# A change to a kernel

A Trainium2 kernel in Tile for eight cores. Each change is traced through the code before it is run; then its result is given, and at the end why.

## The inputs

From the reference program:

~~~python
D_MODEL = 1024
BATCH = 1
SEQ = 1024
DEPTH = 1
CTX_LEN = 256
GRID_W = 64
ATTN_HEADS = 4
ATTN_HEAD_DIM = 64
ATTN_V_DIM = 2 * ATTN_HEAD_DIM
ATTN_QK_W = ATTN_HEADS * 2 * ATTN_HEAD_DIM
ATTN_V_W = ATTN_HEADS * ATTN_V_DIM
CONV_W = 512
CONV_K = 3
MIX_W = ATTN_V_W + CONV_W
PROJ_W = 2 * ATTN_QK_W + ATTN_V_W + 3 * CONV_W
Q_BLOCK = 128
ROPE_BASE = 10000.0
ROT_AXIS = ATTN_HEAD_DIM // 2
N_EXPERTS = 16
CAP_FACTOR = 2
D_EXPERT = 1024
EPS = 1e-6
kernel_name = "hybrid_diffattn_shortconv_ecmoe_dit"
_drawn_inputs = setup_float32
def setup_float32(seed: int = 0) -> dict:
    key = jax.random.key(0)
    ks = jax.random.split(key, 24)
    f32 = jnp.float32
    nrm = lambda k, shape, s: jax.random.normal(k, shape, f32) * s
    gain = lambda k: 1.0 + 0.05 * jax.random.normal(k, (DEPTH, D_MODEL), f32)
    return {
        "x": nrm(ks[0], (BATCH, SEQ, D_MODEL), 1.0),
        "c": nrm(ks[1], (BATCH, D_MODEL), 1.0),
        "ctx": nrm(ks[2], (BATCH, CTX_LEN, D_MODEL), 1.0),
        "c_ctx": nrm(ks[3], (D_MODEL,), 1.0),
        "w_ada": nrm(ks[4], (DEPTH, D_MODEL, 6 * D_MODEL), 0.5 * D_MODEL ** -0.5),
        "b_ada": nrm(ks[5], (DEPTH, 6 * D_MODEL), 0.01),
        "norm_pre_mix": gain(ks[6]),
        "norm_post_mix": gain(ks[7]),
        "norm_pre_ffn": gain(ks[8]),
        "norm_post_ffn": gain(ks[9]),
        "w_in": nrm(ks[10], (DEPTH, D_MODEL, PROJ_W), D_MODEL ** -0.5),
        "conv_w": nrm(ks[11], (DEPTH, CONV_K, CONV_W), CONV_K ** -0.5),
        "lambda_q1": nrm(ks[12], (DEPTH, ATTN_HEAD_DIM), 0.1),
        "lambda_k1": nrm(ks[13], (DEPTH, ATTN_HEAD_DIM), 0.1),
        "lambda_q2": nrm(ks[14], (DEPTH, ATTN_HEAD_DIM), 0.1),
        "lambda_k2": nrm(ks[15], (DEPTH, ATTN_HEAD_DIM), 0.1),
        "subln_g": 1.0 + 0.05 * jax.random.normal(ks[16], (DEPTH, ATTN_V_DIM), f32),
        "w_out": nrm(ks[17], (DEPTH, MIX_W, D_MODEL), MIX_W ** -0.5),
        "w_router": nrm(ks[18], (DEPTH, D_MODEL, N_EXPERTS), D_MODEL ** -0.5),
        "w_gate": nrm(ks[19], (DEPTH, N_EXPERTS, D_MODEL, D_EXPERT), D_MODEL ** -0.5),
        "w_up": nrm(ks[20], (DEPTH, N_EXPERTS, D_MODEL, D_EXPERT), D_MODEL ** -0.5),
        "w_down": nrm(ks[21], (DEPTH, N_EXPERTS, D_EXPERT, D_MODEL), D_EXPERT ** -0.5),
    }
def setup_float32(seed=0):
    import zlib
    import numpy as np
    out = dict(_drawn_inputs(seed))
    spreads = {}
    factors = {'norm_post_ffn': 3.813,
     'lambda_q1': 2.726,
     'lambda_q2': 8.0,
     'lambda_k2': 3.059,
     'subln_g': 3.413}
    for name, (base, spread) in spreads.items():
        noise = np.random.default_rng([zlib.crc32(name.encode()), seed]).standard_normal(out[name].shape)
        drawn = base * np.exp(spread * noise) if base else spread * noise
        out[name] = __import__('jax').numpy.asarray(drawn.astype(out[name].dtype))
    for name, factor in factors.items():
        out[name] = (out[name] * factor).astype(out[name].dtype)
    return out
def setup_inputs():
    return {k: jnp.asarray(v).astype(jnp.bfloat16) for k, v in setup_float32(0).items()}
~~~

## The kernel

This version passes the check below.

~~~python
import math
import numpy as np
from concourse import mybir, bass
dt = mybir.dt
AX = mybir.AxisListType.X
ALU = mybir.AluOpType
AF = mybir.ActivationFunctionType
BF, FH, F32 = dt.bfloat16, dt.float16, dt.float32
M8 = ("core_a", "core_b", "hbm")
M4 = ("core_a", "core_b")
EPS = 1e-6
def input_shard_spec():
    return {
        "w_gate": (None, M8, None, None),
        "w_up": (None, M8, None, None),
        "w_down": (None, M8, None, None),
        "w_ada": (None, None, M8),
        "b_ada": (None, M8),
        "conv_w": (None, None, M4),
    }
def _consts():
    p = np.arange(128)
    ident = np.eye(128)
    R = np.zeros((128, 128))
    for m in range(128):
        b = m % 64
        blk = b // 16
        src, sg = (m + 16, -1.0) if blk in (0, 2) else (m - 16, 1.0)
        R[src, m] = sg
    tri = (p[:, None] < p[None, :]).astype(np.float64)
    ones = np.ones((128, 128))
    iota = np.tile(np.arange(128) - 1000.0, (128, 1))
    mask = np.zeros((128, 4))
    for q in range(128):
        if q % 64 < 4:
            mask[q, q % 64] = 1.0
    c16 = np.concatenate([ident, R, tri, ones, iota, mask, np.tile(np.array([0.0, 1.0, 1.0, 0.0]), (128, 1))], 1).astype(np.float16)
    rows = 16
    row = np.repeat(np.arange(rows), 64).astype(np.float64)
    col = np.tile(np.arange(64), rows).astype(np.float64)
    inv = 10000.0 ** (-np.arange(0, 32, 2) / 32.0)
    ar = row[:, None] * inv[None]
    ac = col[:, None] * inv[None]
    ang = np.concatenate([ar, ar, ac, ac], -1)
    cs = np.stack([np.cos(ang), np.sin(ang)], 0).transpose(0, 2, 1)
    cs = np.concatenate([cs, cs], 1).transpose(1, 0, 2)
    E = np.zeros((48, 16, 128))
    for j in range(3):
        for e in range(16):
            E[j * 16 + e, e, :] = 1.0
    return (c16, np.ascontiguousarray(cs).astype(np.float16), E.reshape(48, 2048).astype(np.float16))
def kernel(tc, ins, outs):
    nc = tc.nc
    out = outs[0]
    G = [list(range(8))]
    V, S, P, T, D = nc.vector, nc.scalar, nc.gpsimd, nc.tensor, nc.sync
    c16_np, cs_np, e48_np = _consts()
    c16_d = nc.inline_tensor(c16_np, name="cst16")
    cs_d = nc.inline_tensor(cs_np, name="cstrope")
    e48_d = nc.inline_tensor(e48_np, name="cste48")
    def after(late, early):
        tc.add_manual_dep(late.ins, early.ins.name, mybir.DependencyInfo(mybir.DependencyClass.Sync, mybir.DependencyReason.DATA),
                          reason="issue order")
    pid = nc.partition_id()
    h = pid // 2
    par = pid % 2
    with tc.sbuf_pool(name="sb", bufs=1) as sb, tc.sbuf_pool(name="wk", bufs=2) as wk, \
            tc.psum_pool(name="pa", bufs=2) as pa, tc.psum_pool(name="pb", bufs=2) as pb, \
            tc.psum_pool(name="pc", bufs=2) as pc:
        def A(name):
            return pa.tile([128, 1024], F32, name=name, tag="a")
        def B(name):
            return pb.tile([128, 512], F32, name=name, tag="b")
        def C(name):
            return pc.tile([128, 512], F32, name=name, tag="c")
        vec = sb.tile([32, 128], BF, name="vec")
        V.memset(vec[:], 0.0)
        s2t = sb.tile([128, 8192], BF, name="s2t", tag="s2")
        wada = s2t[:, 0:6144].rearrange("p (k n) -> p k n", k=8)
        xcT = s2t[:, 6144:8192].rearrange("p (k n) -> p k n", k=8)
        c16 = sb.tile([128, 648], FH, name="c16")
        S.preload_act_table_set("silu_and_others")
        S.dma_start(out=vec[0:8, :], in_=ins["c"][0, :].rearrange("(k p) -> k p", p=128))
        S.dma_start(out=vec[8:16, :], in_=ins["c_ctx"][:].rearrange("(k p) -> k p", p=128))
        S.dma_start(out=vec[16:22, :], in_=ins["b_ada"][0, :].rearrange("(k p) -> k p", p=128))
        S.dma_start(out=vec[22:30, :], in_=ins["norm_pre_mix"][0, :].rearrange("(k p) -> k p", p=128))
        D.dma_start(out=c16[:, 0:128], in_=c16_d[:, 0:128])
        wsrc = ins["w_ada"][0].rearrange("(k p) n -> p k n", p=128)
        for k in range(0, 4, 2):
            D.dma_start(out=wada[:, k:k + 2], in_=wsrc[:, k:k + 2])
        xown = sb.tile([128, 1024], BF, name="xown")
        D.dma_start(out=xown[:], in_=ins["x"][0, bass.ds(pid * 128, 128), :])
        for k in range(4, 8, 2):
            D.dma_start(out=wada[:, k:k + 2], in_=wsrc[:, k:k + 2])
        vecb = sb.tile([32, 128], BF, name="vecb")
        P.memset(vecb[:], 0.0)
        def load_vecb():
            D.dma_start(out=vecb[0:8, :], in_=ins["norm_pre_ffn"][0, :].rearrange("(k p) -> k p", p=128))
            D.dma_start(out=vecb[8:9, :], in_=ins["subln_g"][:, :])
            D.dma_start(out=vecb[9:17, :], in_=ins["norm_post_mix"][0, :].rearrange("(k p) -> k p", p=128))
            D.dma_start(out=vecb[17:25, :], in_=ins["norm_post_ffn"][0, :].rearrange("(k p) -> k p", p=128))
            D.dma_start(out=vecb[25:28, :], in_=ins["conv_w"][0, :, :])
        lam4 = sb.tile([128, 4, 64], BF, name="lam4")
        xn = sb.tile([128, 10, 1024], BF, name="xn", tag="s1")
        wraw = sb.tile([128, 8, 6, 128], BF, name="wraw", tag="s3")
        wi = ins["w_in"][0].rearrange("(k p) (s n) -> p k s n", p=128, n=512)
        def load_x(i):
            return D.dma_start(out=xn[:, i:i + 2], in_=ins["x"][0, i * 128:(i + 2) * 128, :].rearrange("(i p) d -> p i d", p=128))
        def load_w(s):
            return D.dma_start(out=wraw[:, :, s, :], in_=wi[:, :, s, bass.ds(h * 128, 128)])
        load_x(0)
        gated = [load_x(2)]
        load_w(1)
        load_w(0)
        load_x(4)
        load_x(6)
        cs = sb.tile([128, 2, 1088], FH, name="cs", tag="cmp")
        D.dma_start(out=cs[:, :, 0:1024], in_=cs_d[:, :, :])
        D.dma_start(out=c16[:, 128:256], in_=c16_d[:, 128:256])
        D.dma_start(out=xn[:, 8:10], in_=ins["ctx"][0].rearrange("(i p) d -> p i d", p=128))
        for s in (2, 4, 5, 3):
            load_w(s)
            if s == 2:
                D.dma_start(out=c16[:, 256:648], in_=c16_d[:, 256:648])
        load_vecb()
        for j, nme in enumerate(("lambda_q1", "lambda_k1", "lambda_q2", "lambda_k2")):
            D.dma_start(out=lam4[:, j, :], in_=ins[nme][0:1, :].broadcast_to([128, 64]))
        e48 = sb.tile([48, 256], FH, name="e48")
        D.dma_start(out=e48[:], in_=e48_d[:, bass.ds(pid * 256, 256)])
        wr = sb.tile([128, 8, 16], BF, name="wr")
        D.dma_start(out=wr[:], in_=ins["w_router"][0].rearrange("(k p) e -> p k e", p=128))
        wo = sb.tile([128, 8, 1024], BF, name="wo", tag="s7")
        for k in range(0, 8, 2):
            D.dma_start(out=wo[:, k:k + 2], in_=ins["w_out"][0].rearrange("(k p) n -> p k n", p=128)[:, k:k + 2])
        wg, wu, wd = [], [], []
        def load_experts(which, gate=None):
            for e in range(2):
                for lst, nm, tags in ((wg, "w_gate", (None, "s3")), (wu, "w_up", (None, "s4")), (wd, "w_down", ("s2", "s5"))):
                    if (nm + str(e) == "w_down1") != which:
                        continue
                    w_ = sb.tile([128, 8, 1024], BF, name=f"{nm}{e}", tag=tags[e] or f"{nm}{e}")
                    lst.append(w_)
                    for kk in range(0, 8, 2):
                        i_ = D.dma_start(out=w_[:, kk:kk + 2], in_=ins[nm][0, e, kk * 128:(kk + 2) * 128, :].rearrange("(k p) f -> p k f", p=128))
                        if len(chunks) >= 2:
                            after(i_, chunks[-2])
                        chunks.append(i_)
                        if gate is not None:
                            after(i_, gate)
        chunks = []
        ones_t = sb.tile([128, 128], FH, name="ones_t")
        P.memset(ones_t[:], 1.0)
        ident, Rm, tri, ones, iota, mask = (c16[:, 0:128], c16[:, 128:256], c16[:, 256:384], ones_t[:],
                                            c16[:, 512:640], c16[:, 640:644])
        identb = sb.tile([128, 128], BF, name="identb")
        V.tensor_copy(identb[:], ident)
        epst = sb.tile([128, 1], F32, name="epst")
        V.memset(epst[:], EPS)
        negones = sb.tile([128, 128], BF, name="negones")
        P.memset(negones[:], -1.0)
        onesb = sb.tile([128, 1], BF, name="onesb")
        P.memset(onesb[:], 1.0)
        def rms_rstd(dst, ssq, n, w=1):
            m = sb.tile([128, w], F32, name=f"ms{nc_[0]}")
            nc_[0] += 1
            S.activation(m[:], ssq, AF.Ln, bias=epst[:], scale=1.0 / n)
            return S.activation(dst, m[:], AF.Exp, scale=-0.5)
        nc_ = [0]
        def warm(n, rhs=None):
            pw = A("pw")
            for i in range(n):
                i_ = T.matmul(pw[:, 0:512], lhsT=identb[:], rhs=xn[:, 0, 0:512] if rhs is None else rhs, start=True, stop=True)
            return i_
        pv = B("pv")
        pvb = pv[:].bitcast(BF)[:, 0:16]
        T.transpose(pvb, vec[0:16, :], identb[0:16, 0:16])
        csil = sb.tile([128, 2, 8], FH, name="csil")
        i_silu = S.activation(csil[:].rearrange("p a b -> p (a b)"), pvb, AF.Silu)
        after(S.preload_act_table_set("natural_log_exp_and_others"), i_silu)
        pv2 = B("pv2")
        pv2b = pv2[:].bitcast(BF)[:, 0:32]
        T.transpose(pv2b, vec[:], identb[0:32, 0:32])
        cols = sb.tile([128, 64], F32, name="cols")
        V.tensor_copy(cols[:, 0:30], pv2b[:, 0:30])
        pm = B("pm")
        for k in range(8):
            for j in range(6):
                i_ = T.matmul(pm[:, 2 * j:2 * j + 2], lhsT=wada[:, k, j * 128:(j + 1) * 128], rhs=csil[:, :, k],
                              start=k == 0 and j == 0, stop=k == 7, skip_group_check=True)
                if k == 7 and j == 0:
                    for g_ in gated:
                        after(g_, i_)
        pay = sb.tile([128, 14], F32, name="pay")
        V.memset(pay[:, 13:14], 0.0)
        junk = sb.tile([128, 1024], BF, name="junk")
        S.activation(junk[:], xown[:], AF.Square, accum_out=pay[:, 12:13])
        V.tensor_tensor(pay[:, 0:12].rearrange("p (j v) -> p j v", v=2), pm[:, 0:12].rearrange("p (j v) -> p j v", v=2),
                        cols[:, 16:22].unsqueeze(2).broadcast_to([128, 6, 2]), op=ALU.add)
        modr = sb.tile([128, 8, 14], F32, name="modr")
        with tc.collective(replica_groups=G, shared_outs=[modr[:]], sems=1) as cc:
            inc = cc.remote_dma_broadcast_einops(modr[:], pay[:], remote_sem=cc.sems[0], repeat="R p f -> S p R f")
            cc.wait_inc(cc.sems[0], inc, acquire=[modr[:]])
        xT = sb.tile([128, 8, 1092], BF, name="xT", tag="s4")
        P.memset(xT[:, :, 0:1], 0.0)
        P.memset(xT[:, :, 1025:1092], 0.0)
        xps = {}
        def xpose(i):
            pt = B(f"xt{i}") if i % 2 == 0 or i > 7 else C(f"xt{i}")
            xps[i] = pt[:].bitcast(BF).rearrange("p (k t) -> p k t", k=8)
            for k in range(8):
                T.transpose(xps[i][:, k, :], xn[:, i, k * 128:(k + 1) * 128], identb[:])
        def xevac(i):
            dst = xT[:, :, 1 + i * 128:1 + (i + 1) * 128] if i < 8 else xcT[:, :, (i - 8) * 128:(i - 7) * 128]
            if i % 2 == 0:
                V.tensor_copy(dst, xps[i])
            else:
                S.copy(dst, xps[i])
        s5t = sb.tile([128, 8192], FH, name="s5t", tag="s5")
        wp = s5t[:, 0:6144].rearrange("p (s k n) -> p s k n", k=8, s=6)
        wc = s5t[:, 6144:8192].rearrange("p (s k n) -> p s k n", k=8, s=2)
        wr2 = wraw[:].rearrange("p k s n -> p s k n")
        def scale_w1(s, v=0, E=V):
            for k in range(8):
                dst = wp[:, s, k] if v == 0 else wc[:, s - 1, k]
                if E is S:
                    i_ = S.activation(dst, wr2[:, s, k], AF.Copy, scale=s1[:, k, v:v + 1])
                    if i_q:
                        after(i_, i_q[0])
                else:
                    i_ = E.tensor_scalar(dst, wr2[:, s, k], s1[:, k, v:v + 1], None, op0=ALU.mult)
                    if E is P:
                        if pscale:
                            after(i_, pscale[-1])
                        pscale.append(i_)
        pscale, i_q = [], []
        bias = sb.tile([128, 12], F32, name="bias")
        def bias_cols(secs):
            pbias = B("pbias")
            for s in secs:
                for k in range(8):
                    T.matmul(pbias[:, 2 * s:2 * s + 2], lhsT=wr2[:, s, k], rhs=shv[:, k, :],
                             start=s == secs[0] and k == 0, stop=k == 7, skip_group_check=True)
            lo, hi = 2 * min(secs), 2 * max(secs) + 2
            def done():
                V.tensor_copy(bias[:, lo:hi], pbias[:, lo:hi])
            return done
        def view(t_, off, w):
            return t_[:, bass.ds(off, 1024)].rearrange("p (c t) -> p c t", t=128)[:, :, 0:w]
        P0 = par * 64
        mod = sb.tile([128, 8, 12], F32, name="mod")
        mv = mod[:].rearrange("p r (j v) -> p (r j) v", v=2)
        ss = sb.tile([128, 10], F32, name="ss")
        rstd = sb.tile([128, 10], F32, name="rstd")
        s1 = sb.tile([128, 8, 2], F32, name="s1v")
        shv = sb.tile([128, 8, 2], FH, name="shv")
        shb = sb.tile([128, 2, 8, 128], FH, name="shb", tag="OT")
        drstd = sb.tile([128, 10, 128], FH, name="drstd", tag="ds2")
        rsb = sb.tile([128, 1348], FH, name="rsb", tag="hte0")
        csr = sb.tile([128, 2, 1088], FH, name="csr", tag="csr")
        P.memset(rsb[:, 0:1], 0.0)
        P.memset(rsb[:, 1025:1092], 0.0)
        P.memset(csr[:, :, 1024:1088], 0.0)
        P.memset(cs[:, :, 1024:1088], 0.0)
        kT = sb.tile([128, 1280], FH, name="kT", tag="kt")
        qT = sb.tile([128, 512], FH, name="qT")
        qf = qT[:]
        ab = sb.tile([128, 2, 1024], FH, name="ab", tag="t4y")
        abq = sb.tile([128, 2, 8, 64], FH, name="abq", tag="abq")
        btk = sb.tile([128, 2, 1024], FH, name="btk", tag="t4h")
        btq = sb.tile([128, 2, 8, 64], FH, name="btq", tag="sl0")
        def angles(hf):
            sl = slice(hf * 512, (hf + 1) * 512)
            for a_ in range(2):
                V.tensor_tensor(ab[:, a_, sl], pk[:, sl], csr[:, a_, sl], op=ALU.mult)
        def proj_k(hf):
            for k in range(8):
                T.matmul(pk[:, hf * 512:(hf + 1) * 512], lhsT=wp[:, 1, k], rhs=xT[:, k, 1 + hf * 512:1 + (hf + 1) * 512],
                         start=k == 0, stop=k == 7)
        def rotate(dst, bt, ab_):
            pr = C("pr")
            for n_, (l_, r_) in enumerate(((ident, bt[0]), (Rm, bt[1]), (ident, ab_[0]), (Rm, ab_[1]))):
                T.matmul(pr[:], lhsT=l_, rhs=r_, start=n_ == 0, stop=n_ == 3)
            return S.copy(dst, pr[:])
        ET = mybir.EngineType
        with tc.manual_schedule(engines={ET.PE, ET.Activation, ET.DVE}):
            xpose(0)
            xpose(1)
            xevac(0)
            xevac(1)
            V.tensor_copy(mod[:], modr[:, :, 0:12])
            rms_rstd(rstd[:, 0:8], modr[:, :, 12], 1024, 8)
            V.scalar_tensor_tensor(s1[:], mv[:, 8:16, :], 1.0, cols[:, 22:30].unsqueeze(2).broadcast_to([128, 8, 2]),
                                   op0=ALU.add, op1=ALU.mult)
            V.tensor_copy(shv[:], mv[:, 0:8, :])
            scale_w1(1)
            warm(3)
            xpose(2)
            xpose(3)
            warm(3)
            xevac(2)
            xevac(3)
            for i in range(8):
                V.tensor_scalar(drstd[:, i], ident, rstd[:, i:i + 1], None, op0=ALU.mult)
            xpose(4)
            xpose(5)
            px = A("px")
            for hf in range(2):
                T.matmul(px[:, hf * 512:(hf + 1) * 512], lhsT=ones,
                         rhs=drstd[:, hf * 4:(hf + 1) * 4].rearrange("p i t -> p (i t)"), start=True, stop=True)
            pk = A("pk")
            proj_k(0)
            xevac(4)
            xevac(5)
            S.copy(rsb[:, 1:1025], px[:])
            xpose(6)
            xpose(7)
            xevac(6)
            xevac(7)
            bias_done = bias_cols((0, 1))
            scale_w1(0, 0, P)
            for a_ in range(2):
                V.tensor_tensor(csr[:, a_, 0:1024], cs[:, a_, 0:1024], rsb[:, 1:1025], op=ALU.mult)
            proj_k(1)
            angles(0)
            bias_done()
            for i in range(2):
                S.activation(junk[:], xn[:, 8 + i], AF.Square, accum_out=ss[:, 8 + i:9 + i])
            rms_rstd(rstd[:, 8:10], ss[:, 8:10], 1024, 2)
            scale_w1(1, 1, S)
            pq = A("pq")
            pq3 = pq[:, 0:512].rearrange("p (c t) -> p c t", t=64)
            for k in range(8):
                T.matmul(pq3, lhsT=wp[:, 0, k], rhs=view(xT[:, k], P0 + 1, 64), start=k == 0, stop=k == 7)
            for a_ in range(2):
                V.tensor_scalar(btk[:, a_], cs[:, a_, 0:1024], bias[:, 2:3], None, op0=ALU.mult)
            rotate(kT[:, 0:512], (btk[:, 0, 0:512], btk[:, 1, 0:512]), (ab[:, 0, 0:512], ab[:, 1, 0:512]))
            angles(1)
            xpose(8)
            xpose(9)
            for a_ in range(2):
                V.tensor_scalar(btq[:, a_], view(cs[:, a_], P0, 64), bias[:, 0:1], None, op0=ALU.mult)
            rotate(kT[:, 512:1024], (btk[:, 0, 512:1024], btk[:, 1, 512:1024]), (ab[:, 0, 512:1024], ab[:, 1, 512:1024]))
            for a_ in range(2):
                V.tensor_tensor(abq[:, a_], pq3, view(csr[:, a_], P0, 64), op=ALU.mult)
            i_qr = rotate(qT[:], [btq[:, a_].rearrange("p c t -> p (c t)") for a_ in range(2)],
                   [abq[:, a_].rearrange("p c t -> p (c t)") for a_ in range(2)])
            xevac(8)
            xevac(9)
            for i in range(8, 10):
                V.tensor_scalar(drstd[:, i], ident, rstd[:, i:i + 1], None, op0=ALU.mult)
        i_q.append(i_qr)
        pvb_ = C("pvb")
        pvbb = pvb_[:].bitcast(BF)[:, 0:32]
        T.transpose(pvbb, vecb[:], identb[0:32, 0:32])
        V.tensor_copy(cols[:, 30:58], pvbb[:, 0:28])
        scale_w1(2, 0, P)
        for v_ in range(2):
            after(P.tensor_copy(shb[:, v_], shv[:, :, v_:v_ + 1].broadcast_to([128, 8, 128])), pscale[-1])
        pxc = C("pxc")
        T.matmul(pxc[:, 0:256], lhsT=ones, rhs=drstd[:, 8:10].rearrange("p i t -> p (i t)"), start=True, stop=True)
        S.copy(rsb[:, 1092:1348], pxc[:, 0:256])
        pkc = B("pkc")
        for k in range(8):
            T.matmul(pkc[:, 0:256], lhsT=wc[:, 0, k], rhs=xcT[:, k, :], start=k == 0, stop=k == 7)
        kc_ = sb.tile([128, 256], FH, name="kc", tag="wk3")
        V.tensor_tensor(kc_[:], pkc[:, 0:256], rsb[:, 1092:1348], op=ALU.mult)
        V.tensor_scalar(kT[:, 1024:1280], kc_[:], bias[:, 3:4], None, op0=ALU.add)
        PT = sb.tile([128, 2, 5, 1024], FH, name="PT", tag="s1")
        i_mx = []
        def pass1(qh):
            mxp = sb.tile([128, 128], BF, name=f"mxp{qh}")
            P.memset(mxp[:], 0.0)
            mx3 = sb.tile([128, 4, 3], F32, name=f"mx3{qh}")
            for pi, (n0, n1) in enumerate(((0, 512), (512, 1024), (1024, 1280))):
                for ql in range(2):
                    qt = qh * 2 + ql
                    ps = A("ps1")
                    for m in range(2):
                        r0 = m * 64
                        T.matmul(ps[:, m * 512:m * 512 + n1 - n0], lhsT=qf[r0:r0 + 64, qt * 128:(qt + 1) * 128], rhs=kT[r0:r0 + 64, n0:n1],
                                 start=True, stop=True)
                    V.reduce_max(mx3[:, ql:4:2, pi], ps[:].rearrange("p (m x) -> p m x", m=2)[:, :, 0:n1 - n0], axis=AX)
            for m in range(2):
                V.reduce_max(mxp[:, m * 64 + 2 * qh:m * 64 + 2 * qh + 2], mx3[:, 2 * m:2 * m + 2, :], axis=AX)
            pmt = B("pmt")
            pmtb = pmt[:].bitcast(BF)[:, 0:128]
            T.transpose(pmtb, mxp[:], identb[:])
            mxr = sb.tile([128, 2, 128], BF, name=f"mxr{qh}")
            i_mx.append(V.tensor_tensor(mxr[:], pmtb.unsqueeze(1).broadcast_to([128, 2, 128]),
                            mask[:, 2 * qh:2 * qh + 2].unsqueeze(2).broadcast_to([128, 2, 128]), op=ALU.mult))
            return mxr[:].rearrange("p a b -> p (a b)")
        snd = sb.tile([128, 8, 2, 64], FH, name="snd", tag="snd")
        def pass2(qh, mxf):
            po = [C("po"), C("po")]
            def scores(kp):
                st = A("st")
                for k2 in range(2):
                    kt = kp * 2 + k2
                    for m in range(2):
                        r0 = m * 64
                        T.matmul(st[:, m * 512 + k2 * 256:m * 512 + (k2 + 1) * 256], lhsT=kT[r0:r0 + 64, kt * 128:(kt + 1) * 128],
                                 rhs=qf[r0:r0 + 64, qh * 256:(qh + 1) * 256], start=True, stop=False)
                    for m in range(2):
                        r0 = m * 64
                        T.matmul(st[:, m * 512 + k2 * 256:m * 512 + (k2 + 1) * 256], lhsT=negones[r0:r0 + 64, :],
                                 rhs=mxf[r0:r0 + 64, :], start=False, stop=True)
                S.activation(PT[:, qh, kp], st[:], AF.Exp, scale=0.125)
            scores(0)
            for kp in range(5):
                if kp < 4:
                    scores(kp + 1)
                if fill:
                    fill.pop(0)()
                for k2 in range(2):
                    kt = kp * 2 + k2
                    for ql in range(2):
                        for m in range(2):
                            off = m * 512 + k2 * 256 + ql * 128
                            T.matmul(po[ql][:, m * 256:m * 256 + 129], lhsT=PT[:, qh, kp, off:off + 128], rhs=vv[:, kt, 0:129],
                                     start=kt == 0 and m == 0, stop=kt == 9, skip_group_check=True)
            so = sb.tile([128, 2], F32, name=f"so{qh}")
            ro = sb.tile([128, 2], F32, name=f"ro{qh}")
            o1s = []
            for ql in range(2):
                p_ = po[ql]
                rc = sb.tile([128, 2], F32, name=f"rc{qh}{ql}")
                V.reciprocal(rc[:], p_[:].rearrange("p (m f) -> p m f", m=2)[:, :, 128])
                o0 = wk.tile([128, 128], F32, name="o0", tag="o0")
                S.activation(o0[:], p_[:, 0:128], AF.Copy, scale=rc[:, 0:1])
                V.tensor_scalar(rc[:, 1:2], rc[:, 1:2], nlam[:], None, op0=ALU.mult)
                o1 = wk.tile([128, 128], F32, name="o1", tag="o1")
                V.scalar_tensor_tensor(o1[:], p_[:, 256:384], rc[:, 1:2], o0[:], op0=ALU.mult, op1=ALU.add)
                S.activation(junk[:, 0:128], o1[:], AF.Square, accum_out=so[:, ql:ql + 1])
                o1s.append(o1)
            rms_rstd(ro[:], so[:], 128, 2)
            for ql in range(2):
                qt = qh * 2 + ql
                on = wk.tile([128, 128], FH, name="on", tag="on")
                V.tensor_scalar(on[:], o1s[ql][:], ro[:, ql:ql + 1], None, op0=ALU.mult)
                pot = B("pot")
                poth = pot[:].bitcast(FH)[:, 0:128]
                tail_pe.append(T.transpose(poth, on[:], ident))
                V.tensor_scalar(snd[:, 2 * qt:2 * qt + 2, 0, :], poth.rearrange("p (c t) -> p c t", t=64), sg[:], None, op0=ALU.mult)
        tail_pe = []
        mxf0 = pass1(0)
        mxf1 = pass1(1)
        scale_w1(2, 1, P)
        pbv = C("pbv")
        for v_ in range(2):
            for k in range(8):
                T.matmul(pbv[:, v_ * 128:(v_ + 1) * 128], lhsT=shb[:, v_, k], rhs=wr2[:, 2, k], start=k == 0 and v_ == 0, stop=k == 7,
                         skip_group_check=True)
        bvb = sb.tile([128, 2, 128], FH, name="bvb", tag="wk2")
        S.copy(bvb[:].rearrange("p a b -> p (a b)"), pbv[:, 0:256])
        vv = sb.tile([128, 10, 130], FH, name="vv", tag="sl1")
        P.memset(vv[:, :, 128:130], 1.0)
        for i in range(10):
            pvv = C("pvv")
            for k in range(8):
                if i < 8:
                    T.matmul(pvv[:, 0:128], lhsT=xT[:, k, 1 + i * 128:1 + (i + 1) * 128], rhs=wp[:, 2, k], start=k == 0, stop=k == 7)
                else:
                    T.matmul(pvv[:, 0:128], lhsT=xcT[:, k, (i - 8) * 128:(i - 7) * 128], rhs=wc[:, 1, k], start=k == 0, stop=k == 7)
            S.activation(vv[:, i, 0:128], pvv[:, 0:128], AF.Copy, scale=rstd[:, i:i + 1])
            P.tensor_tensor(vv[:, i, 0:128], vv[:, i, 0:128], bvb[:, 0 if i < 8 else 1], op=ALU.add)
        for s in (4, 5, 3):
            scale_w1(s, 0, S)
        lp = sb.tile([128, 2, 64], F32, name="lp", tag="wk1")
        after(V.tensor_tensor(lp[:], lam4[:, 0::2, :], lam4[:, 1::2, :], op=ALU.mult), i_mx[-1])
        ls = sb.tile([128, 2], F32, name="ls")
        V.reduce_sum(ls[:], lp[:], axis=AX)
        le = sb.tile([128, 2], F32, name="le")
        S.activation(le[:], ls[:], AF.Exp)
        nlam = sb.tile([128, 1], F32, name="nlam")
        lam_init = 0.8 - 0.6 * math.exp(-0.3 * 0)
        V.scalar_tensor_tensor(nlam[:], le[:, 1:2], -lam_init, le[:, 0:1], op0=ALU.add, op1=ALU.subtract)
        sg = sb.tile([128, 1], F32, name="sg")
        V.tensor_scalar(sg[:], cols[:, 38:39], 1.0 - lam_init, None, op0=ALU.mult)
        gx = sb.tile([128, 4, 8, 66], FH, name="gx", tag="t4h")
        gcn, xcn, gbn, uu = gx[:, 0], gx[:, 1], gx[:, 2, :, 0:64], gx[:, 3]
        def conv_gx(s, dstt, hf):
            pg = B("pg")
            pg3 = pg[:, 0:264].rearrange("p (c t) -> p c t", t=66)
            for k in range(8):
                T.matmul(pg3, lhsT=wp[:, s, k], rhs=view(xT[:, k], P0, 66)[:, hf * 4:hf * 4 + 4, :], start=k == 0, stop=k == 7)
            V.tensor_tensor(dstt[:, hf * 4:hf * 4 + 4], pg3, view(rsb, P0, 66)[:, hf * 4:hf * 4 + 4], op=ALU.mult)
        def conv_gb():
            pgb = B("pgb")
            pgb3 = pgb[:].rearrange("p (c t) -> p c t", t=64)
            for k in range(8):
                T.matmul(pgb3, lhsT=wp[:, 3, k], rhs=view(xT[:, k], P0 + 1, 64), start=k == 0, stop=k == 7)
            V.tensor_tensor(gbn, pgb3, view(rsb, P0 + 1, 64), op=ALU.mult)
        def conv_out():
            V.tensor_scalar(xcn, xcn, bias[:, 10:11], None, op0=ALU.add)
            V.scalar_tensor_tensor(uu, gcn, bias[:, 8:9], xcn, op0=ALU.add, op1=ALU.mult)
            P.tensor_tensor(uu[:, 0, 0:1], uu[:, 0, 0:1], c16[:, bass.ds(644 + par * 2, 1)], op=ALU.mult)
            P.tensor_tensor(uu[:, 7, 65:66], uu[:, 7, 65:66], c16[:, bass.ds(645 + par * 2, 1)], op=ALU.mult)
            yy = sb.tile([128, 2, 8, 64], F32, name="yy", tag="t4y")
            y0, y1 = yy[:, 0], yy[:, 1]
            V.tensor_scalar(y0, uu[:, :, 0:64], cols[:, 55:56], None, op0=ALU.mult)
            V.scalar_tensor_tensor(y1, uu[:, :, 1:65], cols[:, 56:57], y0, op0=ALU.mult, op1=ALU.add)
            V.scalar_tensor_tensor(y0, uu[:, :, 2:66], cols[:, 57:58], y1, op0=ALU.mult, op1=ALU.add)
            V.scalar_tensor_tensor(snd[:, :, 1, :], gbn, bias[:, 6:7], y0, op0=ALU.add, op1=ALU.mult)
        gcol = sb.tile([128, 2, 8], F32, name="gcol")
        after(V.tensor_tensor(gcol[:, 0, :], mv[:, 16:24, 0], cols[:, 39:47], op=ALU.mult), i_mx[-1])
        after(V.tensor_tensor(gcol[:, 1, :], mv[:, 40:48, 0], cols[:, 47:55], op=ALU.mult), i_mx[-1])
        s2 = sb.tile([128, 8], F32, name="s2v")
        V.scalar_tensor_tensor(s2[:], mv[:, 32:40, 0], 1.0, cols[:, 30:38], op0=ALU.add, op1=ALU.mult)
        sh2 = sb.tile([128, 8], F32, name="sh2v")
        P.tensor_copy(sh2[:], mv[:, 24:32, 0])
        wrs = sb.tile([128, 8, 16], F32, name="wrs")
        wgs = sb.tile([128, 8, 16], F32, name="wgs", tag="wk1")
        P.tensor_tensor(wrs[:], wr[:], s2[:].unsqueeze(2).broadcast_to([128, 8, 16]), op=ALU.mult)
        P.tensor_tensor(wgs[:], wrs[:], gcol[:, 0, :].unsqueeze(2).broadcast_to([128, 8, 16]), op=ALU.mult)
        wbe = sb.tile([128, 8, 16], F32, name="wbe", tag="wk2")
        P.tensor_tensor(wbe[:], wr[:], sh2[:].unsqueeze(2).broadcast_to([128, 8, 16]), op=ALU.mult)
        pbe_ = sb.tile([128, 16], F32, name="pbe_")
        w3 = sb.tile([128, 2, 8, 3, 16], BF, name="w3", tag="hte1")
        be3 = sb.tile([128, 3, 16], BF, name="be3")
        def split3(E, dst, src, tag):
            r_ = sb.tile(list(src.shape), F32, name="r_", tag=tag)
            E.tensor_copy(dst[0], src)
            E.tensor_tensor(r_[:], src, dst[0], op=ALU.subtract)
            E.tensor_copy(dst[1], r_[:])
            E.tensor_tensor(dst[2], r_[:], dst[1], op=ALU.subtract)
        split3(P, [w3[:, 0, :, j] for j in range(3)], wgs[:], "wk3")
        split3(P, [w3[:, 1, :, j] for j in range(3)], wrs[:], "wk3")
        W2all = sb.tile([128, 8, 48], BF, name="W2all")
        W2p = sb.tile([128, 48], BF, name="W2p")
        xw = sb.tile([128, 16], F32, name="xw")
        be = sb.tile([128, 16], F32, name="be")
        woT = sb.tile([128, 8, 128], BF, name="woT", tag="csr")
        def fold_t():
            pwt = B("pwt")
            pwtb = pwt[:].bitcast(BF).rearrange("p (k t) -> p k t", k=8)
            wsl = wo[:, bass.ds(pid, 1), :].rearrange("p a f -> p (a f)")
            for k in range(8):
                T.transpose(pwtb[:, k, :], wsl[:, k * 128:(k + 1) * 128], identb[:])
            V.tensor_copy(woT[:], pwtb)
        def fold_w():
            pw2 = B("pw2")
            for k in range(8):
                T.matmul(pw2[:, 0:48], lhsT=woT[:, k], rhs=w3[:, 0, k].rearrange("p s e -> p (s e)"), start=k == 0, stop=k == 7)
            w2 = sb.tile([128, 16], F32, name="w2")
            V.tensor_reduce(w2[:], pw2[:, 0:48].rearrange("p (s e) -> p e s", s=3), axis=AX, op=ALU.add)
            split3(V, [W2p[:, j * 16:(j + 1) * 16] for j in range(3)], w2[:], "w2r")
            with tc.collective(replica_groups=G, shared_outs=[W2all[:]], sems=1) as cc:
                inc = cc.remote_dma_broadcast_einops(W2all[:], W2p[:], remote_sem=cc.sems[0], repeat="R p f -> S p R f")
                cc.wait_inc(cc.sems[0], inc, acquire=[W2all[:]])
        def fold_x():
            pxw = B("pxw")
            for k in range(8):
                T.matmul(pxw[:, 0:48], lhsT=xT[:, k, bass.ds(pid * 128 + 1, 128)], rhs=w3[:, 1, k].rearrange("p s e -> p (s e)"),
                         start=k == 0, stop=k == 7)
            V.tensor_reduce(xw[:], pxw[:, 0:48].rearrange("p (s e) -> p e s", s=3), axis=AX, op=ALU.add)
            V.tensor_reduce(pbe_[:], wbe[:].rearrange("p k e -> p e k"), axis=AX, op=ALU.add)
            split3(V, [be3[:, j] for j in range(3)], pbe_[:], "ber")
            pbe = B("pbe")
            T.matmul(pbe[:, 0:48], lhsT=onesbb[:], rhs=be3[:].rearrange("p s e -> p (s e)"), start=True, stop=True)
            V.tensor_reduce(be[:], pbe[:, 0:48].rearrange("p (s e) -> p e s", s=3), axis=AX, op=ALU.add)
        onesbb = sb.tile([128, 128], BF, name="onesbb")
        P.memset(onesbb[:], 1.0)
        fill = [lambda: (bias_cols((3, 4, 5))(), conv_gx(4, gcn, 0)), lambda: conv_gx(4, gcn, 1), lambda: conv_gx(5, xcn, 0),
                lambda: conv_gx(5, xcn, 1), conv_gb, lambda: (fold_t(), conv_out()), lambda: (fold_x(), fold_w())]
        pass2(0, mxf0)
        pass2(1, mxf1)
        load_experts(False)
        rec = sb.tile([128, 2, 8, 64], FH, name="rec", tag="sl0")
        with tc.collective(replica_groups=G, shared_outs=[rec[:]], sems=1) as cc:
            inc = cc.remote_dma_broadcast_einops(rec[:], snd[:], remote_sem=cc.sems[0], rearrange="R p S a f -> S p a R f")
            cc.wait_inc(cc.sems[0], inc, acquire=[rec[:]])
        G12 = sb.tile([128, 2, 1024], FH, name="G12")
        G1, G2 = G12[:, 0], G12[:, 1]
        for g in range(2):
            dg = sb.tile([128, 8, 128], FH, name="dg", tag=("ds1", "ds2")[g])
            for k in range(8):
                V.tensor_scalar(dg[:, k], ident, gcol[:, g, k:k + 1], None, op0=ALU.mult)
            pgx = A("pgx")
            for hf in range(2):
                i_ = T.matmul(pgx[:, hf * 512:(hf + 1) * 512], lhsT=ones, rhs=dg[:, hf * 4:(hf + 1) * 4].rearrange("p a b -> p (a b)"),
                              start=True, stop=True)
                after(i_, tail_pe[-1])
            S.copy(G12[:, g], pgx[:])
        warm(7, wo[:, 0, 0:512])
        pmx = [C("pmx"), C("pmx")]
        pW = B("pW")
        sm2 = sb.tile([128, 2], F32, name="sm2")
        gm = sb.tile([128, 1024], F32, name="gm", tag="t4y")
        hh_ = sb.tile([128, 1024], F32, name="hh", tag="t4h")
        hb = sb.tile([128, 1024], BF, name="hb", tag="kt")
        hall = sb.tile([128, 8, 1024], BF, name="hall", tag="s1")
        ssh2 = sb.tile([128, 2], F32, name="ssh2")
        pay2 = sb.tile([128, 84], F32, name="pay2")
        P.memset(pay2[:], 0.0)
        halves = [slice(0, 512), slice(512, 1024)]
        for hf, sl in enumerate(halves):
            for j in range(8):
                a_, hh = divmod(j, 4)
                lhs = rec[:, a_, 2 * hh:2 * hh + 2, :].rearrange("p r t -> p (r t)")
                T.matmul(pmx[hf][:], lhsT=lhs, rhs=wo[:, j, sl], start=j == 0, stop=j == 7)
                if hf == 0:
                    T.matmul(pW[:, 0:48], lhsT=lhs, rhs=W2all[:, j], start=j == 0, stop=j == 7)
            S.activation(junk[:, 0:512], pmx[hf][:], AF.Square, accum_out=sm2[:, hf:hf + 1])
            V.tensor_tensor(gm[:, sl], pmx[hf][:], G1[:, sl], op=ALU.mult)
        sm = sb.tile([128, 1], F32, name="sm")
        V.tensor_tensor(sm[:], sm2[:, 0:1], sm2[:, 1:2], op=ALU.add)
        rm = sb.tile([128, 1], F32, name="rm")
        rms_rstd(rm[:], sm[:], 1024)
        mixw = sb.tile([128, 16], F32, name="mixw")
        V.tensor_reduce(mixw[:], pW[:, 0:48].rearrange("p (s e) -> p e s", s=3), axis=AX, op=ALU.add)
        for hf, sl in enumerate(halves):
            V.scalar_tensor_tensor(hh_[:, sl], gm[:, sl], rm[:], xown[:, sl], op0=ALU.mult, op1=ALU.add)
            S.activation(junk[:, 0:512], hh_[:, sl], AF.Square, accum_out=ssh2[:, hf:hf + 1])
        def send_h(hf, gate=None):
            sl = halves[hf]
            i_ = P.tensor_copy(hb[:, sl], hh_[:, sl])
            if gate is not None:
                after(i_, gate)
                load_experts(True, i_)
            with tc.collective(replica_groups=G, shared_outs=[hall[:, :, sl]], sems=1) as cc:
                inc = cc.remote_dma_broadcast_einops(hall[:, :, sl], hb[:, sl], remote_sem=cc.sems[0], repeat="R p f -> S p R f")
                cc.wait_inc(cc.sems[0], inc, acquire=[hall[:, :, sl]])
        send_h(0)
        lt = sb.tile([128, 16], F32, name="lt")
        V.scalar_tensor_tensor(lt[:], mixw[:], rm[:], xw[:], op0=ALU.mult, op1=ALU.add)
        sh_ = sb.tile([128, 1], F32, name="ssh")
        V.tensor_tensor(sh_[:], ssh2[:, 0:1], ssh2[:, 1:2], op=ALU.add)
        rms_rstd(pay2[:, 16:17], sh_[:], 1024)
        lg = sb.tile([128, 16], F32, name="lg")
        V.scalar_tensor_tensor(lg[:], lt[:], pay2[:, 16:17], be[:], op0=ALU.mult, op1=ALU.add)
        nm = sb.tile([128, 1], F32, name="nm")
        V.tensor_reduce(nm[:], lg[:], axis=AX, op=ALU.max, negate=True)
        ex = sb.tile([128, 16], F32, name="ex")
        es = sb.tile([128, 1], F32, name="es")
        i_ex = S.activation(ex[:], lg[:], AF.Exp, bias=nm[:], accum_out=es[:])
        after(S.preload_act_table_set("silu_and_others"), i_ex)
        V.reciprocal(es[:], es[:])
        b3 = sb.tile([128, 3, 16], BF, name="b3")
        r1 = sb.tile([128, 16], F32, name="r1")
        V.tensor_scalar(b3[:, 0], ex[:], es[:], None, op0=ALU.mult)
        V.scalar_tensor_tensor(r1[:], ex[:], es[:], b3[:, 0], op0=ALU.mult, op1=ALU.subtract)
        V.tensor_copy(b3[:, 1], r1[:])
        V.tensor_tensor(b3[:, 2], r1[:], b3[:, 1], op=ALU.subtract)
        P.tensor_scalar(pay2[:, 0:16], ex[:], es[:], None, op0=ALU.mult)
        pt3 = B("pt3")
        pt3b = pt3[:].bitcast(BF)[0:48, 0:128]
        T.transpose(pt3b, b3[:].rearrange("p a b -> p (a b)"), identb[:])
        i_pay = V.tensor_copy(pay2[0:48, 20:84].bitcast(BF), pt3b)
        affr = sb.tile([128, 8, 84], F32, name="affr", tag="snd")
        with tc.collective(replica_groups=G, shared_outs=[affr[:]], sems=1) as cc:
            inc = cc.remote_dma_broadcast_einops(affr[:], pay2[:], remote_sem=cc.sems[0], repeat="R p f -> S p R f")
            cc.wait_inc(cc.sems[0], inc, acquire=[affr[:]])
        send_h(1, i_pay)
        affT = sb.tile([48, 8, 128], BF, name="affT")
        V.tensor_copy(affT[:], affr[0:48, :, 20:84].bitcast(BF))
        a2 = sb.tile([128, 2, 8], F32, name="a2")
        V.tensor_copy(a2[:], affr[:, :, bass.ds(pid * 2, 2)].rearrange("p r e -> p e r"))
        na2 = sb.tile([128, 2, 8], F32, name="na2")
        V.tensor_scalar(na2[:], a2[:], -1.0, None, op0=ALU.mult)
        rs2 = sb.tile([128, 8], F32, name="rs2")
        V.tensor_copy(rs2[:], affr[:, :, 16])
        zz = sb.tile([128, 8], F32, name="zz")
        V.memset(zz[:], 1.0)
        mo = sb.tile([128, 2, 2048], BF, name="mo", tag="s7")
        OHr = mo[:, 0].rearrange("p (e i s) -> p e i s", i=8, e=2)
        OHg = mo[:, 1].rearrange("p (e i s) -> p e i s", i=8, e=2)
        xs0 = sb.tile([128, 2, 4, 128], BF, name="xs0", tag="abq")
        xs1 = sb.tile([128, 2, 4, 128], BF, name="xs1", tag="csr")
        xsT = lambda e, k: (xs0 if k < 4 else xs1)[:, e, k % 4]
        OT = sb.tile([128, 2, 1024], BF, name="OT", tag="OT")
        yb = sb.tile([128, 2, 1024], BF, name="yb", tag="yb")
        NB = 5
        OTall, yall = [], []
        poss = []
        def rank(e):
            par_ = A("parow")
            for hf in range(2):
                T.matmul(par_[:, hf * 512:(hf + 1) * 512], lhsT=e48[:, e * 128:(e + 1) * 128],
                         rhs=affT[:, hf * 4:(hf + 1) * 4].rearrange("p a b -> p (a b)"), start=True, stop=True)
            arow = sb.tile([128, NB * 128], F32, name="arow", tag="ds2")
            S.copy(arow[:], par_[:, 0:NB * 128])
            cnt = sb.tile([128, 8], F32, name=f"cnt{e}")
            for i in range(NB, 8):
                S.activation(junk[:], par_[:], AF.Sign, bias=na2[:, e, i:i + 1], accum_out=cnt[:, i:i + 1])
            prk = B("prk")
            for i in range(8):
                cmp_ = wk.tile([128, NB * 128], BF, name="cmp_", tag="cmp_")
                V.tensor_scalar(cmp_[:], arow[:], a2[:, e, i:i + 1], None, op0=ALU.is_lt)
                for b_ in range(NB):
                    T.matmul(prk[:, b_:b_ + 1], lhsT=cmp_[:, b_ * 128:(b_ + 1) * 128], rhs=onesb[:],
                             start=i == 0 and b_ == 0, stop=i == 7, skip_group_check=True)
                if e == 0:
                    warm(1, hall[:, 0, 0:512])
            sel = sb.tile([128, 8], FH, name=f"sel{e}")
            V.tensor_scalar(sel[:, NB:8], cnt[:, NB:8], -768.0, None, op0=ALU.is_lt)
            V.tensor_scalar(sel[:, 0:NB], prk[:, 0:NB], 127.5, None, op0=ALU.is_lt)
            inc_ = sb.tile([128, 9], FH, name=f"incp{e}")
            P.memset(inc_[:], 0.0)
            V.tensor_tensor_scan(inc_[:, 1:9], zz[:], sel[:], 0.0, op0=ALU.mult, op1=ALU.add)
            ppos = B("ppos")
            T.matmul(ppos[:, 0:8], lhsT=tri, rhs=sel[:], start=True, stop=False)
            T.matmul(ppos[:, 0:8], lhsT=ones, rhs=inc_[:, 0:8], start=False, stop=True)
            pos = sb.tile([128, 8], F32, name=f"pos{e}")
            V.scalar_tensor_tensor(pos[:], sel[:], -1000.0, ppos[:, 0:8], op0=ALU.mult, op1=ALU.add)
            poss.append(pos)
            for i in range(8):
                V.tensor_scalar(OHr[:, e, i], iota, pos[:, i:i + 1], rs2[:, i:i + 1], op0=ALU.is_equal, op1=ALU.mult)
        def gather(e):
            pxs = [C("pxs"), C("pxs")]
            for i in range(8):
                for k in range(8):
                    T.matmul(pxs[k // 4][:, (k % 4) * 128:(k % 4 + 1) * 128], lhsT=hall[:, i, k * 128:(k + 1) * 128], rhs=OHr[:, e, i],
                             start=i == 0 and k % 4 == 0, stop=i == 7, skip_group_check=True)
            for k in range(4):
                V.tensor_scalar(xs0[:, e, k], pxs[0][:, k * 128:(k + 1) * 128], s2[:, k:k + 1], sh2[:, k:k + 1], op0=ALU.mult, op1=ALU.add)
                S.activation(xs1[:, e, k], pxs[1][:, k * 128:(k + 1) * 128], AF.Identity, scale=s2[:, 4 + k:5 + k], bias=sh2[:, 4 + k:5 + k])
        def weigh(e):
            for i in range(8):
                V.tensor_scalar(OHg[:, e, i], iota, poss[e][:, i:i + 1], a2[:, e, i:i + 1], op0=ALU.is_equal, op1=ALU.mult)
        def share(e):
            po_ = B("poT")
            pob = po_[:].bitcast(BF)
            for i in range(8):
                T.transpose(pob[:, i * 128:(i + 1) * 128], OHg[:, e, i], identb[:])
            V.tensor_copy(OT[:, e], pob)
            o_ = sb.tile([128, 8, 1024], BF, name=f"OTall{e}", tag=("w_gate0", "s1")[e])
            OTall.append(o_)
            with tc.collective(replica_groups=G, shared_outs=[o_[:]], sems=1) as cc:
                inc = cc.remote_dma_broadcast_einops(o_[:], OT[:, e], remote_sem=cc.sems[0], repeat="R p f -> S p R f")
                cc.wait_inc(cc.sems[0], inc, acquire=[o_[:]])
        def ffn(e):
            hTe = sb.tile([128, 8, 128], BF, name="hTe", tag=f"hte{e}")
            for fq in range(2):
                pgt = B("pgt")
                put = C("put")
                for f4 in range(4):
                    f = fq * 4 + f4
                    for k in range(8):
                        T.matmul(pgt[:, f4 * 128:(f4 + 1) * 128], lhsT=wg[e][:, k, f * 128:(f + 1) * 128],
                                 rhs=xsT(e, k), start=k == 0, stop=k == 7)
                    for k in range(8):
                        T.matmul(put[:, f4 * 128:(f4 + 1) * 128], lhsT=wu[e][:, k, f * 128:(f + 1) * 128],
                                 rhs=xsT(e, k), start=k == 0, stop=k == 7)
                sl_ = sb.tile([128, 512], F32, name="sl", tag=("sl0", "sl1")[fq])
                last_silu.append(S.activation(sl_[:], pgt[:], AF.Silu))
                V.tensor_tensor(hTe[:, fq * 4:(fq + 1) * 4].rearrange("p a b -> p (a b)"), sl_[:], put[:], op=ALU.mult)
            for hf in range(2):
                py = A("py")
                for f in range(8):
                    i_ = T.matmul(py[:, 0:512], lhsT=hTe[:, f], rhs=wd[e][:, f, hf * 512:(hf + 1) * 512],
                                  start=f == 0, stop=f == 7)
                if hf == 0:
                    V.tensor_copy(yb[:, e, 0:512], py[:, 0:512])
                else:
                    V.tensor_copy(yb[:, e, 512:768], py[:, 0:256])
                    V.tensor_copy(yb[:, e, 768:1024], py[:, 256:512])
            last_down.append(i_)
            y_ = sb.tile([128, 8, 128], BF, name=f"yall{e}", tag=("t4y", "snd")[e])
            yall.append(y_)
            with tc.collective(replica_groups=G, shared_outs=[y_[:]], sems=1) as cc:
                inc = cc.remote_dma_broadcast_einops(y_[:], yb[:, e].rearrange("p (s f) -> p s f", s=8), remote_sem=cc.sems[0],
                                                     rearrange="R p S f -> S p R f")
                cc.wait_inc(cc.sems[0], inc, acquire=[y_[:]])
        last_silu, last_down = [], []
        rank(0)
        gather(0)
        rank(1)
        ffn(0)
        weigh(0)
        share(0)
        weigh(1)
        share(1)
        gather(1)
        ffn(1)
        after(S.preload_act_table_set("natural_log_exp_and_others"), last_silu[-1])
        pf = [A("pf"), A("pf")]
        for q in range(2):
            for r in range(8):
                for i in range(4):
                    i_ = T.matmul(pf[q][:, i * 128:(i + 1) * 128], lhsT=OTall[0][:, r, (q * 4 + i) * 128:(q * 4 + i + 1) * 128], rhs=yall[0][:, r],
                                  start=r == 0 and i == 0, stop=False, skip_group_check=True)
                    if r == 0 and i == 0:
                        after(i_, last_down[-1])
        fs = sb.tile([128, 8, 128], BF, name="fs", tag="kt")
        for q in range(2):
            for r in range(8):
                for i in range(4):
                    T.matmul(pf[q][:, i * 128:(i + 1) * 128], lhsT=OTall[1][:, r, (q * 4 + i) * 128:(q * 4 + i + 1) * 128], rhs=yall[1][:, r],
                             start=False, stop=r == 7, skip_group_check=True)
            S.copy(fs[:, q * 4:(q + 1) * 4].rearrange("p a b -> p (a b)"), pf[q][:, 0:512])
        ff = sb.tile([128, 1024], BF, name="ff", tag="ds1")
        with tc.collective(replica_groups=G, shared_outs=[ff[:]], sems=1) as cc:
            inc = cc.remote_dma_broadcast_einops(ff[:].rearrange("p (r f) -> p r f", r=8), fs[:], remote_sem=cc.sems[0],
                                                 rearrange="R p S f -> S p R f")
            cc.wait_inc(cc.sems[0], inc, acquire=[ff[:]])
        sf = sb.tile([128, 1], F32, name="sf")
        S.activation(junk[:], ff[:], AF.Square, accum_out=sf[:])
        rf = sb.tile([128, 1], F32, name="rf")
        rms_rstd(rf[:], sf[:], 1024)
        ht2 = sb.tile([128, 1024], F32, name="ht2", tag="t4y")
        ob = sb.tile([128, 1024], BF, name="ob", tag="ds2")
        oall = sb.tile([128, 8, 1024], BF, name="oall", tag="s7")
        for hf in range(2):
            sl = slice(hf * 512, (hf + 1) * 512)
            V.scalar_tensor_tensor(ht2[:, sl], ff[:, sl], rf[:], G2[:, sl], op0=ALU.mult, op1=ALU.mult)
            V.tensor_tensor(ob[:, sl], ht2[:, sl], hh_[:, sl], op=ALU.add)
            with tc.collective(replica_groups=G, shared_outs=[oall[:, :, sl]], sems=1) as cc:
                inc = cc.remote_dma_broadcast_einops(oall[:, :, sl], ob[:, sl], remote_sem=cc.sems[0], repeat="R p f -> S p R f")
                cc.wait_inc(cc.sems[0], inc, acquire=[oall[:, :, sl]])
            D.dma_start(out=out[0, :, sl].rearrange("(r p) f -> p r f", p=128), in_=oall[:, :, sl])
~~~

## The check

Each version is built for the chip and then run in the instruction-level simulator with its race detector on. The run must end, and the outputs must be finite and agree with the reference within bounds. A version can fail by a data race, a semaphore race, a deadlock, NaN or inf, wrong values, a read of memory that it has not written, or a refusal by the build. The simulator fills memory that was never written with NaN and refuses most reads of bytes that still belong to an earlier tile. Tile gives a tile its slot at its first write; tiles of one tag take their slots in the order in which the code first writes them, while other ready work may be reordered; a deadlock over slots is found when the kernel is built.

## Change 1, to the kernel above

~~~diff
--- before.py
+++ after.py
@@ -1,5 +1,7 @@
 import math
 import numpy as np
+from concourse.libnrt import PhysicalAddress
+from concourse.replica_groups import get_dma_mask_from_physical, logical_to_physical_core_id
 from concourse import mybir, bass
 dt = mybir.dt
 AX = mybir.AxisListType.X
@@ -799,12 +801,31 @@
         rms_rstd(rf[:], sf[:], 1024)
         ht2 = sb.tile([128, 1024], F32, name="ht2", tag="t4y")
         ob = sb.tile([128, 1024], BF, name="ob", tag="ds2")
-        oall = sb.tile([128, 8, 1024], BF, name="oall", tag="s7")
+        oall = sb.tile([128, 2, 8, 512], BF, name="oall", tag="s7")
+        for hf in range(2):
+            for r4 in range(2):
+                P.memset(oall[:, hf, r4 * 4:r4 * 4 + 4].bitcast(F32), 0.0)
         for hf in range(2):
             sl = slice(hf * 512, (hf + 1) * 512)
             V.scalar_tensor_tensor(ht2[:, sl], ff[:, sl], rf[:], G2[:, sl], op0=ALU.mult, op1=ALU.mult)
             V.tensor_tensor(ob[:, sl], ht2[:, sl], hh_[:, sl], op=ALU.add)
-            with tc.collective(replica_groups=G, shared_outs=[oall[:, :, sl]], sems=1) as cc:
-                inc = cc.remote_dma_broadcast_einops(oall[:, :, sl], ob[:, sl], remote_sem=cc.sems[0], repeat="R p f -> S p R f")
-                cc.wait_inc(cc.sems[0], inc, acquire=[oall[:, :, sl]])
-            D.dma_start(out=out[0, :, sl].rearrange("(r p) f -> p r f", p=128), in_=oall[:, :, sl])
+        with tc.collective(replica_groups=G, shared_outs=[oall[:]], sems=2) as cc:
+            for arm in tc.SwitchCoreId([mybir.EngineType.Pool]):
+                rank_ = arm.logical % 8
+                base = arm.logical - rank_
+                phys = [logical_to_physical_core_id(base + r, arm.node_id_4, trn_type="TRN2") for r in range(8)]
+                if rank_ == 0:
+                    P.tensor_copy(oall[:, 0, 0], ob[:, 0:512])
+                    P.tensor_copy(oall[:, 1, 0], ob[:, 512:1024])
+                    total = sum(bin(get_dma_mask_from_physical(phys[r], phys[0])).count("1") for r in range(1, 8))
+                    cc.wait_entry_barrier(synchronizes=[oall[:]])
+                    for hf in range(2):
+                        cc.wait_inc(cc.sems[hf], total, acquire=[oall[:, hf]])
+                else:
+                    pa = PhysicalAddress.from_phys(phys[0], node_id=arm.node_id_4)
+                    for hf in range(2):
+                        cc.remote_dma(oall[:, hf, rank_], ob[:, hf * 512:(hf + 1) * 512], remote_sem=cc.sems[hf], pid=pa.pnc,
+                                      routing_id=pa.rid, dma_engine_mask=get_dma_mask_from_physical(phys[rank_], phys[0]))
+        for hf in range(2):
+            sl = slice(hf * 512, (hf + 1) * 512)
+            D.dma_start(out=out[0, :, sl].rearrange("(r p) f -> p r f", p=128), in_=oall[:, hf])
~~~

### Trace

1. The hunks, in the diff's order.
 - Two imports: `PhysicalAddress`, `get_dma_mask_from_physical`, `logical_to_physical_core_id`.
 - `oall` goes from `[128, 8, 1024]` to `[128, 2, 8, 512]` BF, same tag `"s7"`.
 - Four `P.memset` calls zero `oall` through an F32 view.
 - Two broadcasts with one semaphore each become one collective with `sems=2`, holding a per-core switch on Pool.
 - Rank 0 copies its own rows and waits; ranks 1 to 7 each send two blocks to `phys[0]`.
 - Two output DMAs move after the collective and read `oall[:, hf]`.

2. Imports and names. `pa = PhysicalAddress.from_phys(...)` rebinds `pa`, the name of the PSUM pool that `def A(name): return pa.tile(...)` reads when called. Is `A` called afterwards? The last calls are `pf = [A("pf"), A("pf")]`, before `fs`. `warm` also calls `A`, last in `rank(0)`. The `with` statement leaves by the context manager it already holds, so the rebinding harms nothing. `rank_` differs from the function `rank`, and `base` and `phys` are new.

3. Slot and size. The old tile holds 8 x 1024 x 2 = 16384 bytes per partition; the new one 2 x 8 x 512 x 2 = 16384. Tag `s7` holds `wo` (16384), `mo` (8192), then `oall`, so its size is unchanged. The first write is now the memset instead of the remote write. It waits for the release of `mo`, whose last readers are the `gather(1)` matmuls on `OHr` and the `share(1)` transposes of `OHg`. Neither depends on `oall`, so this wait makes no cycle.

4. The memsets. For `hf=0, r4=0` the view is `oall[:, 0, 0:4]`, 4 x 512 bf16, or 4 x 256 F32. For `r4=1` it is ranks 4 to 7, and `hf=1` repeats both. All 16 blocks are covered. The operand is in SBUF, starts on 4 bytes and has an even innermost run, which is legal on Pool. After these four, no byte of `oall` is unwritten on any core. That settles uninitialised reads at the output DMAs, even on cores that receive nothing.

5. Rank 0's local rows. `P.tensor_copy(oall[:, 0, 0], ob[:, 0:512])` writes after a Pool memset of the same bytes. Both shapes are `[128, 512]`. Each partition belongs to the same Q7 core in both instructions, and Tile tracks the write after write. `ob` comes from the Vector `tensor_tensor` of each half, and Tile supplies that wait too. The SBUF operands cause no PSUM question.

6. Senders. For rank 1 the destination is `oall[:, 0, 1]` and then `oall[:, 1, 1]`; rank 4 uses index 4 and rank 7 index 7. Rank 0 itself fills index 0. The blocks are disjoint, so no two writers meet on core 0. Each source is 128 x 512 bf16, matching its destination.

7. Could a peer's write reach core 0 before the memset there? The code has `cc.wait_entry_barrier(synchronizes=[oall[:]])` only in the rank 0 arm; the sender arms call `cc.remote_dma` directly. `shared_outs=[oall[:]]` declares the destination, and the kernel's other collectives also send with no explicit entry wait. Whether `remote_dma` takes the ready wait itself is in the builder, whose lines are left out. The explicit call in the arm that sends nothing fits such a rule, but the printed lines do not decide it. This stays a residual risk, not a finding.

8. Semaphore counts. `total` adds the number of bits of `get_dma_mask_from_physical(phys[r], phys[0])` for r = 1..7. A sender passes `get_dma_mask_from_physical(phys[rank_], phys[0])`, the same argument order, so each sender's bits match its term. The Trainium skill's DMA page says each participating engine's last descriptor is a strongly ordered +1 that lands after that engine's data. If a remote send gives one increment per mask bit, seven sends give exactly `total`, and no subset reaches it. Half 0 uses `sems[0]` and half 1 `sems[1]`, so halves cannot fill each other's count. Whether the remote form increments per bit is not shown by the kernel.

9. Hang. Rank 0 waits for both semaphores and each of seven peers issues both sends unconditionally. Ranks 1 to 7 wait for no data. No peer waits on rank 0's result, so the data waits form no cycle.

10. Output DMA order and indices. For `hf=0` the destination `out[0, :, 0:512]`, rearranged to `p r f`, is `[128, 8, 512]`, and the source `oall[:, 0]` is `[128, 8, 512]`. For `hf=1` the columns are 512:1024. The layout is right. On rank 0 the acquires on `oall[:, 0]` and `oall[:, 1]` precede the reads. On the other ranks the last local write is the memset, and Tile orders it before the DMA.

11. What values does each core store? Before, `repeat="R p f -> S p R f"` gave every receiver S all eight R blocks, so every core wrote the full result. Now rank 0 stores it. On rank 3, `oall[:, 0, 3]` is never written locally: the `remote_dma` destination belongs to `phys[0]`, and no `tensor_copy` runs in that arm. So rank 3 sends its own row block to core 0 and its `oall` remains 0.0 in all sixteen blocks. Its two output DMAs then write 1024 x 1024 zeros. Ranks 1, 2 and 4 to 7 do the same. These DMAs run outside the switch, on every core.

12. Does anything make those cores' `out` irrelevant? `input_shard_spec` shards inputs only, and no printed line declares the output as belonging to core 0. `out` is indexed with the full 1024 rows on each core, as a replicated result would be. The check says outputs must agree with the reference. Zeros are finite, so they escape the NaN test, but they disagree wherever the reference is nonzero. If only core 0 is compared, the values there are the old ones.

13. Weighing. The slot, shapes, blocks, own-row copy and halves hold up. The riskiest access for a pass is the remote write into core 0's `oall` after its memset, which relies on the entry barrier at the senders. What is certain on every schedule is that seven cores output all zeros; only the scope of the comparison could excuse it. The forecast is wrong values, with real doubt, since the zero fill looks designed for a result read from core 0 alone.

Verdict before the run: it gives wrong values (chance of passing: 42 in 100).

### Result

The version passed the check.

## Why change 1 passed

A near version read memory that it had not written, or went out of bounds:

~~~text
concourse.bass_interp.WorkerFailure: Worker process crashed during simulation: 2 (exit code 1), 3 (exit code 1), 4 (exit code 1), 5 (exit code 1), 6 (exit code 1), 7 (exit code 1), 8 (exit code 1)
Worker 2 raised RuntimeError: Attempt to read data for sbuf tensor oall_2224 (id: 192) accessed memory that's potentially conflicting with
- mo_1362 (line 666, id: 144)
(The other workers' errors are in this exception's `raised`, and on stderr.)
~~~

From that version to this one:

~~~diff
--- before.py
+++ after.py
@@ -803,5 +803,7 @@
         ob = sb.tile([128, 1024], BF, name="ob", tag="ds2")
         oall = sb.tile([128, 2, 8, 512], BF, name="oall", tag="s7")
-        P.memset(oall[:, :, :, 0:1], 0.0)
+        for hf in range(2):
+            for r4 in range(2):
+                P.memset(oall[:, hf, r4 * 4:r4 * 4 + 4].bitcast(F32), 0.0)
         for hf in range(2):
             sl = slice(hf * 512, (hf + 1) * 512)
~~~

The place most easily broken is the pair of output DMAs, which stand outside the switch and read all of `oall[:, hf]` on every core. On ranks 1 to 7 nothing lands in `oall`: the `tensor_copy` calls belong to the rank 0 arm, and each `cc.remote_dma` targets core 0. The loop `P.memset(oall[:, hf, r4 * 4:r4 * 4 + 4].bitcast(F32), 0.0)` writes all 16 blocks, so those DMAs read zeros the tile owns.

The near version cleared only `oall[:, :, :, 0:1]`, one of 512 columns per block. In the blocks of `hf=0` the other 511 still held `mo`, the earlier tile of tag `s7`; `mo` takes 8192 of the 16384 bytes, so the blocks of `hf=1` lie past it, over the older `wo`. Workers 2 to 8 crashed, seven of them, likely ranks 1 to 7; worker 2's message names `oall_2224` against `mo_1362`. The rule, that most reads of bytes of an earlier tile are refused, comes from the check's text, and this message shows one such read.

On core 0, the two copies and fourteen sends, two from each of seven peers, fill every block. The acquires of `cc.wait_inc` hold its two output DMAs, which follow the join and so wait for the largest total over the arms.

Ranks 1 to 7 store zeros, so the pass implies that their output is not held against the reference, likely only core 0's is; no printed line says so.

On a chip. No chip run of this version is shown, and a pass in the simulator leaves that open.

The trace in hindsight. Step 12 went wrong: "no printed line declares the output as belonging to core 0" was taken as grounds for comparing all eight cores, and step 13 made that the forecast. The code pointed the other way: every peer sends to `phys[0]` alone, and the full zero fill serves no purpose on core 0, whose blocks are all overwritten. Step 13 noticed this and still ranked the zeros first.

Step 9's "Rank 0 waits for both semaphores" is inexact: `cc.wait_inc` there executes nothing by default and holds later accesses of the acquired buffers. Step 10 omitted that the join pads the other arms to the largest count. Step 11's "is never written locally" overlooks the memset, which step 4 had counted and which its own next sentence relies on.

Steps 3 and 4 hold, and step 4 closed the real risk by covering all 16 blocks. Step 7's question about a remote write ahead of the memset is not answered by a printed line; the run reported no race.

To carry over. When an all-core broadcast becomes a gather to one core, check that every byte still read on the other cores has a local write, and do not assume that their outputs are compared.
